# A change to a kernel

A Trainium2 kernel in raw Bass. Each change is traced through the code before it is run; then its result is given, and at the end why.

## The inputs

From the reference program:

~~~python
D_MODEL = 2048
BATCH = 1
SEQ = 256
DEPTH = 2
PE_DIM = 256
ATTN_HEADS = 8
ATTN_HEAD_DIM = 128
ATTN_WIDTH = ATTN_HEADS * ATTN_HEAD_DIM
MOBA_BLOCK = 256
MOBA_TOPK = 3
Q_CHUNK = 128
ROPE_DIM = ATTN_HEAD_DIM // 4
ROPE_THETA = 500000.0
SSD_WIDTH = D_MODEL - ATTN_WIDTH
SSD_HEAD_DIM = 64
SSD_HEADS = SSD_WIDTH // SSD_HEAD_DIM
SSD_GROUPS = 2
SSD_HEADS_PER_GROUP = SSD_HEADS // SSD_GROUPS
SSD_STATE = 128
SSD_CONV = 4
SSD_CHUNK = 256
SSD_CONV_DIM = SSD_WIDTH + 2 * SSD_GROUPS * SSD_STATE
MIX_WIDTH = ATTN_WIDTH + SSD_WIDTH
IN_PROJ_DIM = 3 * ATTN_WIDTH + SSD_WIDTH + SSD_CONV_DIM + SSD_HEADS
D_FF = 5632
FFN_CONV = 3
DEEPNORM_ALPHA = (2 * DEPTH) ** 0.25
DEEPNORM_BETA = (8 * DEPTH) ** -0.25
LN_EPS = 1e-5
RMS_EPS = 1e-6
kernel_name = "hybrid_moba_ssd_convffn_deepnorm"
~~~

The reference program's inputs, by name, type and shape:

~~~text
x: float32 [1, 256, 2048]
p: float32 [2, 1, 256, 256]
positions: int32 [1, 256]
w_in: float32 [2, 2048, 5648]
attn_norm_g: float32 [2, 1024]
ssd_conv_w: float32 [2, 4, 1536]
ssd_conv_b: float32 [2, 1536]
ssd_dt_bias: float32 [2, 16]
ssd_a_log: float32 [2, 16]
ssd_d: float32 [2, 16]
ssd_norm_g: float32 [2, 1024]
w_out: float32 [2, 2048, 2048]
ln1_g: float32 [2, 2048]
ln1_b: float32 [2, 2048]
w_up: float32 [2, 2048, 11264]
ffn_conv_w: float32 [2, 3, 11264]
ffn_conv_b: float32 [2, 11264]
w_down: float32 [2, 5632, 2048]
w_pe_gate: float32 [2, 2048, 2048]
w_pe_proj: float32 [2, 256, 2048]
ln2_g: float32 [2, 2048]
ln2_b: float32 [2, 2048]
~~~

## The kernel

This version passes the check below. Parts that the changes do not touch are left out, as marked.

~~~python
from contextlib import ExitStack
import numpy as np
import concourse.bass as bass
from concourse import mybir
F32 = mybir.dt.float32
F32R = mybir.dt.float32r
I32 = mybir.dt.int32
ACT = mybir.ActivationFunctionType
ALU = mybir.AluOpType
AX_X = mybir.AxisListType.X
P = 128
D_MODEL, SEQ, DEPTH, PE_DIM = 2048, 256, 2, 256
HALVES = SEQ // P
KT = D_MODEL // P
CHUNK = 512
CHUNKS = D_MODEL // CHUNK
HEADS, HD = 8, 128
ATTN_WIDTH = HEADS * HD
SSD_HEADS, SSD_HD, SSD_GROUPS = 16, 64, 2
XBC_TILES, X_TILES, Z_TILES = 12, 8, 8
# ... lines 21 to 24 left out
ALPHA = float((2 * DEPTH) ** 0.25)
LN_EPS, RMS_EPS = 1e-5, 1e-6
# ... lines 27 to 31 left out
U_QK = U_Z + Z_TILES
U_WS = U_QK + 16
# ... lines 34 to 41 left out
UNITS = U_DN2 + FF2 // 4 * CHUNKS
# ... lines 43 to 45 left out
G_QK = G_Z + Z_TILES
G_WS = G_QK + 8
# ... lines 48 to 56 left out
RAW, RING, BANKS = 2, 4, 4
AHEAD = RING - 1
WS_ORDER = [(0, 0), (1, 0), (0, 1), (1, 1), (2, 0), (2, 1), (3, 0), (3, 1)]
MIXES = 2 + HEADS // 2
assert UNITS % RING == 0 and GROUPS % BANKS == 0
C_XW, C_XB, C_SN, C_AN, C_D = 0, 48, 60, 68, 76
C_L1G, C_L1B = 84, 100
C_FW, C_FB = 116, 116 + 3 * 2 * FF_TILES
COLS = C_FB + 2 * FF_TILES
K_ID, K_ONE, K_TRI, K_AMASK, K_SMASK, K_FREQ = 0, 128, 256, 384, 768, 1024
CONSTS = 1040
TWO_PI_PARTS = []
_rest = 2 * np.pi
for _bits in (2 ** -2, 2 ** -9, 2 ** -15, 2 ** -21):
    _part = float(np.floor(_rest / _bits) * _bits)
    TWO_PI_PARTS.append(_part)
    _rest -= _part
TWO_PI_PARTS.append(float(_rest))
ROUND = 1.5 * 2.0 ** 23
V_CHAIN = 1024
G_CHAIN = 256
def build(nc, x_tok, pT, pos, weights, wdt, cols, cols_in, rows, gb, consts, out):
    with ExitStack() as ctx:
        ctx.enter_context(nc.allow_non_contiguous_dma(reason="small parameter rows"))
        place = [(nc.sbuf_base + 31) // 32 * 32]
        def keep(name, shape, dt=F32):
            size = int(np.prod(shape[1:])) * 4
            t = nc.alloc_sbuf_tensor_at(name, shape, dt, offset=place[0])
            place[0] += (size + 31) // 32 * 32
            return t
        hT = keep("hT", [P, KT, 2 * SEQ], F32R)
        acc = keep("acc", [P, HALVES, D_MODEL])
        raw = [keep(f"raw{i}", [P, UNIT]) for i in range(RAW)]
        split = [keep(f"split{i}", [P, 2, UNIT], F32R) for i in range(RING)]
        cst = keep("cst", [P, CONSTS])
        col = keep("col", [P, COLS])
        col_in = keep("col_in", [P, 2 * KT])
        row = keep("row", [P, 32])
        cos = keep("cos", [P, HALVES, 32])
        sin = keep("sin", [P, HALVES, 32])
# ... lines 97 to 103 stand in the diff
        xpad = [keep(f"xpad{i}", [P, 3 + SEQ]) for i in range(2)]
        region = place[0]
        def at(name, kib, shape, dt=F32):
            off = region + int(kib * 1024)
            assert off + int(np.prod(shape[1:])) * 4 <= nc.sbuf_usable_end, name
            return nc.alloc_sbuf_tensor_at(name, shape, dt, offset=off)
        xbT = at("xbT", 0, [P, X_TILES, SEQ])
        bcT = at("bcT", 8, [P, 4, SEQ])
        zs = at("zs", 12, [P, Z_TILES, SEQ])
# ... lines 113 to 120 left out
        sq = [at(f"sq{i}", 65 + i, [P, SEQ]) for i in range(2)]
        rms_s = at("rms_s", 67, [P, SEQ])
        rope = xpad[0][:, 3:3 + SEQ].rearrange("p (a n) -> p a n", a=2)
        tmp = xpad[1][:, 3:3 + SEQ]
        conv = [at(f"conv{i}", 49 + i, [P, SEQ]) for i in range(2)]
        oT = at("oT", 0, [P, HEADS, SEQ])
# ... lines 127 to 144 left out
        gp = [ctx.enter_context(nc.psum_tensor(f"gp{i}", [P, 512], F32)) for i in range(BANKS)]
        xq = [ctx.enter_context(nc.psum_tensor(f"xq{i}", [P, 512], F32)) for i in range(4)]
        ident, ones, tri = cst[:, K_ID:K_ID + P], cst[:, K_ONE:K_ONE + P], cst[:, K_TRI:K_TRI + P]
        amask = cst[:, K_AMASK:K_AMASK + 384]
        smask = cst[:, K_SMASK:K_SMASK + 256]
        def sem(name):
            return ctx.enter_context(nc.semaphore(name))
        raw_in = [sem(f"raw_in{i}") for i in range(RAW)]
        x_in = [sem(f"x_in{c}") for c in range(CHUNKS)]
        pos_in, start_in, par_in, col_in_in, p_in, gb_in, gbl_in, out_in = (sem(n) for n in (
            "pos_in", "start_in", "par_in", "col_in_in", "p_in", "gb_in", "gbl_in", "out_in"))
# ... lines 156 to 162 stand in the diff
        da_ready, acs_mm, acs_ready, acsT_mm, acsT_ready = (sem(n) for n in (
            "da_ready", "acs_mm", "acs_ready", "acsT_mm", "acsT_ready"))
        xconv_done, xsilu_done, zsilu_done, cb_mm, cb_ready, xt_mm, xdt_ready = (sem(n) for n in (
            "xconv_done", "xsilu_done", "zsilu_done", "cb_mm", "cb_ready", "xt_mm", "xdt_ready"))
        row_mm, seg_done, segexp_done, m_done, y_mm, y_read = (sem(n) for n in (
# ... lines 168 to 174 stand in the diff
        prT_mm, prT_ready, o_mm, osq_done, orms_mm, on_done = (sem(n) for n in (
            "prT_mm", "prT_ready", "o_mm", "osq_done", "orms_mm", "on_done"))
        ln_norm, ln_mm, ln_aff, ln_res = (sem(n) for n in ("ln_norm", "ln_mm", "ln_aff", "ln_res"))
        p_hi, p_ready, gate_read = sem("p_hi"), sem("p_ready"), sem("gate_read")
        col_in_set = sem("col_in_set")
        half_done = sem("half_done")
        factors_ready, fin_norm, fin_done = sem("factors_ready"), sem("fin_norm"), sem("fin_done")
        conv_done, silu_done, prod_done, ffhi_done, ff_ready = (sem(n) for n in (
# ... lines 183 to 185 left out
        def _(sp):
# ... lines 187 to 203 left out
            sp.wait_ge(lo_done, DEPTH * UNITS - RAW + 1)
# ... lines 205 to 213 left out
        def _(pool):
# ... lines 215 to 218 left out
            with pool.Fori(0, DEPTH) as l:
                count = [0]
                def link(ins):
                    count[0] += 1
                    ins.then_inc(g_chain, 1)
                    pool.wait_ge(g_chain, G_CHAIN * l + count[0])
# ... lines 225 to 311 left out
        def _(act):
# ... lines 313 to 316 left out
            with act.Fori(0, DEPTH) as l:
                def hi(i, u=None, step=0):
                    more, more_raw = (0, 0) if u is None else (step * u, step // RAW * u)
                    act.wait_ge(raw_in[i % RAW], 16 * (UNITS // RAW * l + more_raw + i // RAW + 1))
                    act.wait_ge(unit_used, UNITS * l + more + i + 1)
                    s.activation(split[i % RING][:, 0, :], raw[i % RAW][:, :], ACT.Copy).then_inc(hi_done, 1)
# ... lines 323 to 333 left out
                for i in range(U_V + 2, U_XBC):
                    if i == U_V + 3:
                        act.wait_ge(ang_done, 1)
                        s.activation(sin[:, :, 0:16], angle[:, 0, :].rearrange("p (h f) -> p h f", f=16), ACT.Sin,
                                     scale=-1.0)
                        s.activation(sin[:, :, 16:32], angle[:, 0, :].rearrange("p (h f) -> p h f", f=16), ACT.Sin)
                        for part in range(2):
                            last = s.activation(cos[:, :, 16 * part:16 * part + 16],
                                                angle[:, 1, :].rearrange("p (h f) -> p h f", f=16), ACT.Sin)
                        last.then_inc(trig_done, 1)
                    if i == U_V + 5:
                        act.wait_ge(par_in, 48 * l + 48)
                        s.activation(wdt_s[:, :, 0:16], wdt_raw[:, :, :], ACT.Copy).then_inc(wdt_hi, 1)
                    hi(i + AHEAD)
                s.activation(row[:, 16:32], row[:, 16:32], ACT.Exp).then_inc(a_exp, 1)
                act.wait_ge(dt_pre, l + 1)
                s.activation(dtx[:, 2, :], dtx[:, 1, :], ACT.Exp, scale=-1.0).then_inc(dt_exp, 1)
# ... lines 351 to 355 left out
                for j in range(Z_TILES):
                    hi(U_Z + j + AHEAD)
                    act.wait_ge(gemm_evac, BANKS + GROUPS * l + G_Z + j + 1)
                    s.activation(zs[:, j, :], zs[:, j, :], ACT.Silu).then_inc(zsilu_done, 1)
                def y_square(j):
                    act.wait_ge(yg_done, X_TILES * l + j + 1)
# ... lines 362 to 371 stand in the diff
                    s.activation(dst[:, h0:h0 + 2, :], xq[3][:, :].rearrange("p (h t) -> p h t", h=2), ACT.Copy
                                 ).then_inc(qkT_ready, 1)
                for h in range(SSD_HEADS):
                    act.wait_ge(seg_done, SSD_HEADS * l + h + 1)
# ... lines 376 to 394 stand in the diff
                    t, st = sco[h % 2], stat[:, h % 2, :]
                    s.activation(t[:, 0:128], t[:, 0:128], ACT.Exp, bias=st[:, 0:1], accum_out=st[:, 2:3])
                    s.activation(t[:, 128:384], t[:, 128:384], ACT.Exp, bias=st[:, 1:2], accum_out=st[:, 3:4]
                                 ).then_inc(exp_done, 1)
                def head_prT(h):
                    act.wait_ge(prT_mm, HEADS * l + h + 1)
                    if h >= 2:
                        act.wait_ge(o_mm, HEADS * l + h - 1)
                    s.activation(prT[h % 2][:, :], xq[1][:, 0:384], ACT.Copy).then_inc(prT_ready, 1)
                def head_out(h):
                    act.wait_ge(o_mm, HEADS * l + h + 1)
                    if h >= 2:
                        act.wait_ge(orms_mm, HEADS * l + h - 1)
                    s.activation(oT[:, h, :], xq[2][:, 0:SEQ], ACT.Copy)
                    s.activation(sq[h % 2][:, :], xq[2][:, 0:SEQ], ACT.Square).then_inc(osq_done, 1)
                for h in range(HEADS):
# ... lines 411 to 416 stand in the diff
                    if h >= 2:
                        head_out(h - 2)
                    if h >= 1:
                        head_prT(h - 1)
                    if h == 5:
# ... lines 422 to 430 stand in the diff
                    act.wait_ge(gemm_evac, BANKS + GROUPS * l + g)
                    for half in range(HALVES):
                        s.activation(emb[:, half, c * CHUNK:(c + 1) * CHUNK], gp[(g + half) % BANKS][:, :], ACT.Copy
                                     ).then_inc(gemm_evac, 1)
                head_out(HEADS - 2)
                head_prT(HEADS - 1)
# ... lines 437 to 444 stand in the diff
                    mix_hi(kt, oT[:, kt:kt + 2, :], 2)
                hi(U_PA + 1 + AHEAD)
                for i in range(U_WA, U_PB - 1):
                    hi(i + AHEAD)
# ... lines 449 to 452 left out
                for i in range(U_PB + 4, U_UP1):
                    c, r = divmod(i - U_GATE, 4)
                    hi(i + AHEAD)
                    if r == 3:
                        act.wait_ge(unit_used, RING + UNITS * l + i + 1)
# ... lines 458 to 466 left out
                for first, tiles, u0, d0 in ((0, FF1, U_UP1, U_DN1), (FF1, FF2, U_UP2, U_DN2)):
# ... lines 468 to 470 left out
                    with act.Fori(0, tiles // 2 - 1) as u:
                        for b in range(2):
                            i = u0 + 2 + 2 * b
                            act.wait_ge(prod_done, FF_TILES * l + 2 * u + (first + b + 3))
                            s.activation(ffT[:, bass.ds(2 * u + b, 1), 0:SEQ].rearrange("p a n -> p (a n)"),
                                         prod[b][:, :], ACT.Copy).then_inc(ffhi_done, 1)
# ... lines 477 to 479 left out
                    last = tiles - 2
                    act.wait_ge(prod_done, FF_TILES * l + first + last + 3)
                    s.activation(ffT[:, last, 0:SEQ], prod[0][:, :], ACT.Copy).then_inc(ffhi_done, 1)
# ... lines 483 to 485 left out
                    act.wait_ge(prod_done, FF_TILES * l + first + last + 4)
                    s.activation(ffT[:, last + 1, 0:SEQ], prod[1][:, :], ACT.Copy).then_inc(ffhi_done, 1)
                    if first == 0:
# ... lines 489 to 491 left out
                        act.wait_ge(unit_used, RING + UNITS * l + U_UP2)
# ... lines 493 to 497 left out
            for half in range(HALVES):
                t = acc[:, half, 0:CHUNK]
                s.activation(t, t, ACT.Identity, scale=ln[:, half, 2:3], bias=ln[:, half, 3:4]).then_inc(fin_norm, 1)
        @block.vector
        def _(dve):
# ... lines 503 to 506 left out
            v.memset(ln[:, :, 2], 1.0)
            v.memset(ln[:, :, 3], 0.0)
            v.memset(col_in[:, KT:2 * KT], 0.0)
            v.memset(col_in[:, 0:KT], 1.0).then_inc(col_in_set, 1)
            start = [0]
            def first(ins):
                start[0] += 1
                ins.then_inc(v_chain, 1)
                dve.wait_ge(v_chain, start[0])
# ... lines 516 to 521 stand in the diff
            first(last)
            first(v.tensor_scalar(ang[:, 3, :], ang[:, 2, :], float(1 / (2 * np.pi)), None, ALU.mult))
            first(v.tensor_scalar(ang[:, 3, :], ang[:, 3, :], ROUND, None, ALU.add))
            first(v.tensor_scalar(ang[:, 3, :], ang[:, 3, :], ROUND, None, ALU.subtract))
            for part in TWO_PI_PARTS:
                first(v.scalar_tensor_tensor(ang[:, 2, :], ang[:, 3, :], -part, ang[:, 2, :], ALU.mult, ALU.add))
            PI = 3.1415925
            first(v.tensor_scalar(angle[:, 0, :], ang[:, 2, :], PI, -PI, ALU.min, ALU.max))
            first(v.tensor_scalar(ang[:, 2, :], ang[:, 2, :], float(np.pi / 2), None, ALU.add))
# ... lines 531 to 533 left out
            with dve.Fori(0, DEPTH) as l:
                count = [start[0]]
                def link(ins):
                    count[0] += 1
                    ins.then_inc(v_chain, 1)
                    dve.wait_ge(v_chain, V_CHAIN * l + count[0])
                def lo(i, u=None, step=0):
                    more = 0 if u is None else step * u
                    dve.wait_ge(hi_done, UNITS * l + more + i + 1)
                    v.tensor_tensor(split[i % RING][:, 1, :], raw[i % RAW][:, :],
                                    split[i % RING][:, 0, :].bitcast(F32), ALU.subtract).then_inc(lo_done, 1)
                def group(g, i, more=0):
                    dve.wait_ge(unit_used, UNITS * l + more + (RING + i + 1))
                    return gp[g % BANKS]
                def sum_parts(g, i, dst, more=0):
                    bank = group(g, i, more)
                    v.tensor_reduce(dst, bank[:, :].rearrange("p (a t) -> p t a", a=2), AX_X, ALU.add
                                    ).then_inc(gemm_evac, 1)
                def normalise(c):
                    for half in range(HALVES):
                        t = acc[:, half, c * CHUNK:(c + 1) * CHUNK]
                        last = v.tensor_scalar(t, t, ln[:, half, 2:3], ln[:, half, 3:4], ALU.mult, ALU.add)
                    last.then_inc(ln_norm, 1)
                def split_hT(n, unit):
                    for kt in range(KT):
                        dve.wait_ge(ln_aff, 2 * KT * l + KT * n + kt + 1)
                        link(v.tensor_copy(hT[:, kt, 0:SEQ], lnf[kt % 2][:, :]))
                        v.tensor_tensor(hT[:, kt, SEQ:2 * SEQ], lnf[kt % 2][:, :], hT[:, kt, 0:SEQ].bitcast(F32),
                                        ALU.subtract).then_inc(hT_ready, 1)
# ... lines 563 to 590 left out
                for half in range(HALVES):
                    t = dtx[:, 0, 16 * half:16 * half + 16]
                    last = v.tensor_tensor(t, t, row[:, 0:16], ALU.add)
# ... lines 594 to 610 left out
                def taps(xp, o, w, n, b):
                    link(v.tensor_scalar(o[:, :], xp[:, 3:3 + SEQ], w(n - 1), b, ALU.mult, ALU.add))
                    for k in range(n - 1):
                        last = v.scalar_tensor_tensor(o[:, :], xp[:, 4 - n + k:4 - n + k + SEQ], w(k), o[:, :],
# ... lines 615 to 618 left out
                for j in range(XBC_TILES):
# ... lines 620 to 624 left out
                    taps(xp, o, lambda k: col[:, C_XW + 4 * j + k:C_XW + 4 * j + k + 1], 4,
                         col[:, C_XB + j:C_XB + j + 1]).then_inc(xconv_done, 1)
                    if j == 3:
                        dve.wait_ge(acs_mm, l + 1)
                        v.tensor_copy(acs[:, :, :], xq[1][:, 0:32].rearrange("p (h n) -> p h n", h=2)
# ... lines 630 to 636 stand in the diff
                    if j in (1, 2):
                        dve.wait_ge(cb_mm, SSD_GROUPS * l + j)
                        v.tensor_copy(cb[:, j - 1, :], xq[j][:, 0:384]).then_inc(cb_ready, 1)
                    if 3 <= j < 7:
                        half, q = (j - 3) // 2, (j - 3) % 2
                        dve.wait_ge(xt_mm, 4 * l + j - 2)
                        bank = xq[3 if j % 2 else 0]
                        v.tensor_tensor(xdt[:, half, CHUNK * q:CHUNK * (q + 1)].rearrange("p (h d) -> p h d", d=SSD_HD),
                                        bank[:, :].rearrange("p (h d) -> p h d", d=SSD_HD),
                                        dtx[:, 10, 16 * half + 8 * q:16 * half + 8 * q + 8].unsqueeze(2)
                                        .to_broadcast([P, 8, SSD_HD]), ALU.mult).then_inc(xdt_ready, 1)
                    lo(U_Z + j + AHEAD)
                def qk_out(c):
                    for half in range(HALVES):
                        if c >= 2:
                            dve.wait_ge(qkT_mm, 8 * l + 2 * c - 2)
                        v.tensor_copy(qk_tok[c % 2][:, half, :], group(G_QK + 2 * c + half, U_QK + 4 * c + 3)[:, :]
                                      ).then_inc(gemm_evac, 1)
                def y_gate(j):
                    dve.wait_ge(y_mm, SSD_HEADS * l + 2 * j + 2)
                    v.scalar_tensor_tensor(tmp, xbT[:, j, :], col[:, C_D + j:C_D + j + 1], xq[1][:, 0:SEQ],
                                           ALU.mult, ALU.add).then_inc(y_read, 1)
# ... lines 659 to 677 stand in the diff
                    dve.wait_ge(row_mm, SSD_HEADS * l + h + 1)
                    if h >= 2:
                        dve.wait_ge(m_done, SSD_HEADS * l + h - 1)
                    v.scalar_tensor_tensor(seg[h % 2][:, 0:256], xq[0][:, 0:256], acs[:, 0, h:h + 1], smask[:, 0:256],
                                           ALU.subtract, ALU.add)
                    v.scalar_tensor_tensor(seg[h % 2][:, 256:384], xq[0][:, 128:256], acs[:, 1, h:h + 1],
                                           smask[:, 0:128], ALU.subtract, ALU.add).then_inc(seg_done, 1)
# ... lines 685 to 699 stand in the diff
                    if h == 0:
                        dve.wait_ge(m_done, SSD_HEADS * l + SSD_HEADS)
                    if h >= 2:
                        dve.wait_ge(prT_mm, HEADS * l + h - 1)
                    v.scalar_tensor_tensor(t[:, :], xq[0][:, 0:384], SCALE, amask, ALU.mult, ALU.add
                                           ).then_inc(sc_read, 1)
                    dve.wait_ge(sc_read, HEADS * l + h + 1)
                    v.tensor_reduce(st[:, 0:1], t[:, 0:128], AX_X, ALU.max, negate=True)
                    v.tensor_reduce(st[:, 1:2], t[:, 128:384], AX_X, ALU.max, negate=True).then_inc(max_done, 1)
                def head_probs(h):
                    t, st = sco[h % 2], stat[:, h % 2, :]
                    dve.wait_ge(exp_done, HEADS * l + h + 1)
                    link(v.reciprocal(st[:, 4:6], st[:, 2:4]))
                    v.tensor_scalar(t[:, 0:128], t[:, 0:128], st[:, 4:5], None, ALU.mult)
                    v.tensor_scalar(t[:, 128:384], t[:, 128:384], st[:, 5:6], None, ALU.mult).then_inc(prob_done, 1)
                def out_rows(g, i, c, half, keep_scale, more=0, dc=None):
                    bank = group(g, i, more)
                    t = (acc[:, half, c * CHUNK:(c + 1) * CHUNK] if dc is None
                         else acc[:, half, bass.ds(dc + c * CHUNK, CHUNK)])
                    if keep_scale:
                        v.scalar_tensor_tensor(t, t, ALPHA, bank[:, :], ALU.mult, ALU.add).then_inc(gemm_evac, 1)
                    else:
                        v.tensor_tensor(t, t, bank[:, :], ALU.add).then_inc(gemm_evac, 1)
                for h in range(HEADS):
                    if h == 3:
                        dve.wait_ge(ln_res, 1 + 4 * CHUNKS * l + 2 * CHUNKS)
                    if h in (3, 4, 6):
                        c = {3: 0, 4: 1, 6: 2}[h]
                        for half in range(HALVES):
# ... lines 729 to 753 stand in the diff
                lo(U_PA + 1 + AHEAD)
                def rows_and_stats(g, i, c, early=None):
                    if early:
                        dve.wait_ge(half_done, 2 * l + early)
                        t = acc[:, 0, c * CHUNK:(c + 1) * CHUNK]
                        v.tensor_tensor(t, t, gp[g % BANKS][:, :], ALU.add).then_inc(gemm_evac, 1)
# ... lines 760 to 766 left out
                    for half in range(HALVES):
                        dve.wait_ge(gemm_evac, BANKS + GROUPS * l + g + half + 1)
                        last = v.bn_stats(bn[:, half, 6 * c:6 * c + 6], acc[:, half, c * CHUNK:(c + 1) * CHUNK])
                    return last
                def norm_factors():
                    v.memset(ln[:, :, 5], 0.0)
                    for half in range(HALVES):
# ... lines 774 to 787 stand in the diff
                        dve.wait_ge(gemm_evac, BANKS + GROUPS * l + G_WA)
                    lo(U_WA + 2 * c + AHEAD)
                    if c:
                        rows_and_stats(G_WA + 2 * c - 2, U_WA + 2 * c - 1, c - 1)
                    lo(U_WA + 2 * c + 1 + AHEAD)
                link(rows_and_stats(G_WA + 6, U_WA + 7, 3, 1))
# ... lines 794 to 797 left out
                def gate_rows(c):
                    for half in range(HALVES):
# ... lines 800 to 806 left out
                        last = v.scalar_tensor_tensor(t, t, ALPHA, gated[half][:, :], ALU.mult, ALU.add)
# ... lines 808 to 815 left out
                for first_pair, tiles, u0, d0, gu, gd in ((0, FF1, U_UP1, U_DN1, G_UP1, G_DN1),
                                                          (FF1, FF2, U_UP2, U_DN2, G_UP2, G_DN2)):
                    with dve.Fori(0, tiles // 2) as u:
                        links = [count[0]]
                        def loop_link(ins):
                            links[0] += 1
                            ins.then_inc(v_chain, 1)
                            dve.wait_ge(v_chain, V_CHAIN * l + 8 * u + links[0])
# ... lines 824 to 868 left out
        def _(pe):
            t = nc.tensor
            def mm_(out_ap, lhsT, rhs, start, stop):
                return t.matmul(out_ap, lhsT, rhs, start=start, stop=stop, skip_group_check=True)
            pe.sem_inc(unit_used, RING)
            pe.wait_ge(start_in, 16)
            with pe.Fori(0, DEPTH) as l:
# ... lines 876 to 881 left out
                def last_unit(i, lhs, kts, g):
                    w = weights_of(i)
                    for half in range(HALVES):
                        bank = gp[(g + half) % BANKS]
                        for n, kt in enumerate(kts):
# ... lines 887 to 891 left out
                            ins = mm_(bank[:, :], a_lo, w_hi, False, n == len(kts) - 1)
# ... lines 893 to 895 left out
                def a_unit(i, lhs, kts, g, first, last, ready=None, u=None, step=0, more=0):
                    w = weights_of(i, u, step)
                    banks = [bank_free(g + half, more) if first else gp[(g + half) % BANKS]
                             for half in range(HALVES)]
                    for n, kt in enumerate(kts):
                        if ready is not None:
                            ready(kt)
                        w_hi, w_lo = (w[:, part, CHUNK * n:CHUNK * (n + 1)] for part in range(2))
                        for half in range(HALVES):
                            a_hi = lhs[:, kt, P * half:P * (half + 1)]
                            a_lo = lhs[:, kt, SEQ + P * half:SEQ + P * (half + 1)]
                            mm_(banks[half][:, :], a_hi, w_hi, first and n == 0, False)
                            mm_(banks[half][:, :], a_hi, w_lo, False, False)
                            ins = mm_(banks[half][:, :], a_lo, w_hi, False, last and n == len(kts) - 1)
                    ins.then_inc(unit_used, 1)
                def b_unit(i, g, u=None, step=0, more=0):
                    w = weights_of(i, u, step)
                    bank = bank_free(g, more)
                    for kt in range(KT):
                        mm_(bank[:, :], w[:, 0, P * kt:P * (kt + 1)], hT[:, kt, :], kt == 0, False)
                        ins = mm_(bank[:, 0:SEQ], w[:, 1, P * kt:P * (kt + 1)], hT[:, kt, 0:SEQ], False, kt == KT - 1)
                    ins.then_inc(unit_used, 1)
                def norm_transpose(n, kt):
# ... lines 919 to 922 left out
                    for half in range(HALVES):
                        ins = t.transpose(xq[kt % 4][:, P * half:P * (half + 1)],
# ... lines 925 to 939 left out
                for half in range(HALVES):
                    for kt in range(KT):
                        mm_(xq[0][:, 32 * half:32 * half + 32], hT[:, kt, P * half:P * (half + 1)], wdt_s[:, kt, :],
                            kt == 0, False)
                        ins = mm_(xq[0][:, 32 * half:32 * half + 16], hT[:, kt, SEQ + P * half:SEQ + P * (half + 1)],
                                  wdt_s[:, kt, 0:16], False, kt == KT - 1)
                ins.then_inc(dt_mm, 1)
                for j in range(XBC_TILES):
                    if j == 2:
# ... lines 949 to 952 left out
                        mm_(xq[1][:, 16:32], tri, da[1], False, True).then_inc(acs_mm, 1)
                    if j == 5:
                        pe.wait_ge(acs_ready, l + 1)
                        for half in range(HALVES):
                            ins = t.transpose(xq[2][0:16, P * half:P * (half + 1)], acs[:, half, :], ident)
                        ins.then_inc(acsT_mm, 1)
                    b_unit(U_XBC + j, G_XBC + j)
                for j in range(Z_TILES):
                    if j in (1, 2):
                        g = j - 1
                        if g == 0:
                            pe.wait_ge(xsilu_done, XBC_TILES * l + XBC_TILES)
                            pe.wait_ge(acsT_ready, l + 1)
                        mm_(xq[j][:, 0:256], bcT[:, g, 0:P], bcT[:, 2 + g, :], True, True)
                        mm_(xq[j][:, 256:384], bcT[:, g, P:SEQ], bcT[:, 2 + g, P:SEQ], True, True).then_inc(cb_mm, 1)
                    if 3 <= j < 7:
# ... lines 969 to 971 left out
                        for n in range(4):
                            ins = t.transpose(xq[3 if j % 2 else 0][:, P * n:P * (n + 1)], xbT[:, 4 * q + n, P * half:P * (half + 1)],
                                              ident)
                        ins.then_inc(xt_mm, 1)
                    b_unit(U_Z + j, G_Z + j)
                def decay_row(h):
                    if h:
# ... lines 979 to 986 stand in the diff
                        pe.wait_ge(xdt_ready, 4 * l + 4)
                    elif h % 2 == 0:
                        pe.wait_ge(y_read, X_TILES * l + h // 2)
                    pe.wait_ge(m_done, SSD_HEADS * l + h + 1)
                    p0 = SSD_HD * (h % 2)
                    mm_(xq[1][p0:p0 + SSD_HD, 0:SEQ], xdt[:, 0, SSD_HD * h:SSD_HD * (h + 1)], mm[h % 2][:, 0:256],
# ... lines 993 to 1003 stand in the diff
                        pe.wait_ge(qkT_ready, 8 * l + 2 * c + b)
                    for n in range(2):
                        for half in range(HALVES):
                            ins = t.transpose(xq[3][:, SEQ * n + P * half:SEQ * n + P * (half + 1)],
                                              qk_tok[c % 2][:, half, HD * (2 * b + n):HD * (2 * b + n + 1)], ident)
                    ins.then_inc(qkT_mm, 1)
                for h in range(SSD_HEADS):
# ... lines 1011 to 1018 stand in the diff
                           h % 4 == 3)
                y_head(SSD_HEADS - 2)
                y_head(SSD_HEADS - 1)
                def scores(h):
                    if h == 0:
                        pe.wait_ge(seg_done, SSD_HEADS * l + SSD_HEADS)
                    else:
                        pe.wait_ge(sc_read, HEADS * l + h)
# ... lines 1027 to 1031 left out
                    mm_(xq[0][:, 128:384], qT[:, h, P:SEQ], kT[:, h, :], True, True).then_inc(sc_mm, 1)
                def prob_transposes(h):
                    if h:
                        pe.wait_ge(prT_ready, HEADS * l + h)
                    pe.wait_ge(prob_done, HEADS * l + h + 1)
                    for n in range(3):
                        ins = t.transpose(xq[1][:, P * n:P * (n + 1)], sco[h % 2][:, P * n:P * (n + 1)], ident)
                    ins.then_inc(prT_mm, 1)
                def values(h):
# ... lines 1041 to 1047 stand in the diff
                        ).then_inc(o_mm, 1)
                def out_sums(h):
# ... lines 1050 to 1056 stand in the diff
                    if h >= 1:
# ... lines 1058 to 1065 stand in the diff
                        out_sums(h - 3)
# ... lines 1067 to 1073 stand in the diff
                prob_transposes(HEADS - 1)
                out_sums(HEADS - 3)
                pe.wait_ge(p_ready, l + 1)
                embed(U_PA, G_PA)
                values(HEADS - 1)
# ... lines 1079 to 1084 stand in the diff
                for r in range(7):
                    a_unit(U_WA + r, hT, range(4 * (r % 2), 4 * (r % 2) + 4), G_WA + 2 * (r // 2), r % 2 == 0,
                           r % 2 == 1, pair_ready if r < 2 else None)
                last_unit(U_WA + 7, hT, range(4, 8), G_WA + 6)
                for n in range(2):
# ... lines 1090 to 1096 left out
                for first, tiles, u0, d0, gu, gd in ((0, FF1, U_UP1, U_DN1, G_UP1, G_DN1),
# ... lines 1098 to 1101 left out
                    def down(i, c, r, deep, u=None, ready=False):
                        kts = range(4 * r, 4 * r + 4)
                        more, gmore = (0, 0) if u is None else (12, 4 * u)
                        if ready:
                            pe.wait_ge(ff_ready, FF_TILES * l + first + 4 * r + 4)
# ... lines 1107 to 1126 left out
def kernel(**inputs):
# ... lines 1128 to 1167 left out
        c[:, C_FB:COLS] = a["ffn_conv_b"][l].reshape(2, FF_TILES, P).transpose(2, 1, 0).reshape(P, -1)
        rows[l, :, 0:16] = a["ssd_dt_bias"][l]
        rows[l, :, 16:32] = a["ssd_a_log"][l]
    consts = np.zeros((P, CONSTS), np.float32)
    i = np.arange(P)
    consts[:, K_ID:K_ID + P] = np.eye(P)
    consts[:, K_ONE:K_ONE + P] = 1.0
    consts[:, K_TRI:K_TRI + P] = i[:, None] <= i[None, :]
    hidden = np.float32(-3e38)
    query_key = np.where(i[None, :] <= i[:, None], np.float32(0), hidden)
    consts[:, K_AMASK:K_AMASK + P] = query_key
    consts[:, K_AMASK + 2 * P:K_AMASK + 3 * P] = query_key
    consts[:, K_SMASK:K_SMASK + P] = query_key.T
    consts[:, K_FREQ:K_FREQ + 16] = np.float32(1.0) / (np.float32(500000.0) ** (np.arange(0, 32, 2, dtype=np.float32)
# ... lines 1182 to 1209 left out
~~~

## The check

Each version is built for the chip and then run in the instruction-level simulator with its race detector on. The run must end, and the outputs must be finite and agree with the reference within bounds. A version can fail by a data race, a semaphore race, a deadlock, NaN or inf, wrong values, a read of memory that it has not written, or a refusal by the build. The simulator fills memory that was never written with NaN and refuses most reads of bytes that still belong to an earlier tile.

## Change 1, to the kernel above

~~~diff
--- before.py
+++ after.py
@@ -97,7 +97,8 @@
         dtx = keep("dtx", [P, 12, 32])
         angle = dtx[:, 8:10, :]
         acs = keep("acs", [P, HALVES, 16])
-        acsT = keep("acsT", [16, SEQ])
+        acsT = keep("acsT", [48, SEQ], F32R)
+        pick = keep("pick", [48, 16], F32R)
         stat = keep("stat", [P, 2, 8])
         bn = keep("bn", [P, HALVES, 6 * CHUNKS])
         ln = keep("ln", [P, HALVES, 6])
@@ -156,7 +157,7 @@
         hi_done, lo_done, unit_used = sem("hi_done"), sem("lo_done"), sem("unit_used")
         gemm_evac = sem("gemm_evac")
         hT_ready, mixhi_done, mix_ready = sem("hT_ready"), sem("mixhi_done"), sem("mix_ready")
-        v_chain, a_chain, g_chain = sem("v_chain"), sem("a_chain"), sem("g_chain")
+        v_chain, g_chain = sem("v_chain"), sem("g_chain")
         ang_done, trig_done = sem("ang_done"), sem("trig_done")
         wdt_hi, wdt_ready, dt_mm, dt_pre, dt_exp, a_exp = (sem(n) for n in (
             "wdt_hi", "wdt_ready", "dt_mm", "dt_pre", "dt_exp", "a_exp"))
@@ -168,7 +169,7 @@
             "row_mm", "seg_done", "segexp_done", "m_done", "y_mm", "y_read"))
         yg_done, ysq_done, yrms_mm, yrms_read, yn_done = (sem(n) for n in (
             "yg_done", "ysq_done", "yrms_mm", "yrms_read", "yn_done"))
-        orms_read, root_done = sem("orms_read"), sem("root_done")
+        orms_read, root_done, spread_mm = sem("orms_read"), sem("root_done"), sem("spread_mm")
         rope_done, qkT_mm, qkT_ready = sem("rope_done"), sem("qkT_mm"), sem("qkT_ready")
         sc_mm, sc_read, max_done, exp_done, prob_done = (sem(n) for n in (
             "sc_mm", "sc_read", "max_done", "exp_done", "prob_done"))
@@ -362,10 +363,8 @@
                     if j >= 2:
                         act.wait_ge(yrms_mm, X_TILES * l + j - 1)
                     s.activation(sq[j % 2][:, :], zs[:, j, :], ACT.Square).then_inc(ysq_done, 1)
-                def inverse_root(n):
-                    s.activation(tmp, rms_s[:, :], ACT.Ln).then_inc(a_chain, 1)
-                    act.wait_ge(a_chain, 3 * l + n + 1)
-                    s.activation(tmp, tmp, ACT.Exp, scale=-0.5).then_inc(root_done, 1)
+                def mix_hi(kt, src, tiles=4):
+                    s.activation(hT[:, kt:kt + tiles, 0:SEQ], src, ACT.Copy).then_inc(mixhi_done, 1)
                 def qkT_evac(c, b):
                     act.wait_ge(qkT_mm, 8 * l + 2 * c + b + 1)
                     dst, h0 = (kT if c % 2 else qT), 4 * (c // 2) + 2 * b
@@ -376,19 +375,15 @@
                     s.activation(seg[h % 2][:, :], seg[h % 2][:, :], ACT.Exp).then_inc(segexp_done, 1)
                     if h >= 3 and h % 2:
                         y_square(h // 2 - 1)
-                    if h == 11:
-                        act.wait_ge(yrms_read, SSD_GROUPS * l + 1)
-                        inverse_root(0)
                     if h == 10:
                         act.wait_ge(ln_res, 1 + 4 * CHUNKS * l + 2 * CHUNKS)
                     if h >= 6 and h % 4 >= 2:
                         qkT_evac((h - 6) // 4, h % 4 - 2)
                     hi(U_QK + h + AHEAD)
-                def mix_hi(kt, src, tiles=4):
-                    s.activation(hT[:, kt:kt + tiles, 0:SEQ], src, ACT.Copy).then_inc(mixhi_done, 1)
-                act.wait_ge(yn_done, X_TILES * l + 4)
-                act.wait_ge(unit_used, RING + UNITS * l + U_WS)
-                mix_hi(8, zs[:, 0:4, :])
+                    if h == SSD_HEADS - 1:
+                        act.wait_ge(unit_used, RING + UNITS * l + U_WS - 1)
+                        act.wait_ge(yn_done, X_TILES * l + 4)
+                        mix_hi(8, zs[:, 0:4, :])
                 y_square(X_TILES - 1)
                 def head_exp(h):
                     act.wait_ge(max_done, HEADS * l + h + 1)
@@ -411,6 +406,7 @@
                     head_exp(h)
                     if h == 1:
                         act.wait_ge(yn_done, X_TILES * l + 8)
+                        act.wait_ge(unit_used, RING + UNITS * l + U_WS)
                         mix_hi(12, zs[:, 4:8, :])
                     if h in (1, 2):
                         qkT_evac(3, h - 1)
@@ -422,9 +418,6 @@
                         act.wait_ge(p_in, 16 * l + 16)
                         s.activation(p_s[:, :, 0:SEQ], p_raw[:, :, :], ACT.Copy).then_inc(p_hi, 1)
                     hi(U_WS + h + AHEAD)
-                    if h == 0:
-                        act.wait_ge(yrms_read, SSD_GROUPS * l + 2)
-                        inverse_root(1)
                 def emb_evac(c):
                     unit, g = (U_PA + c, G_PA + 2 * c) if c < 2 else (U_PB + c - 2, G_PB + 2 * c - 4)
                     act.wait_ge(unit_used, RING + UNITS * l + unit + 1)
@@ -437,8 +430,6 @@
                 hi(U_PA + AHEAD)
                 head_out(HEADS - 1)
                 emb_evac(0)
-                act.wait_ge(orms_read, l + 1)
-                inverse_root(2)
                 emb_evac(1)
                 for kt in range(0, HEADS, 2):
                     act.wait_ge(on_done, HEADS * l + kt + 2)
@@ -516,6 +507,8 @@
             dve.wait_ge(pos_in, 16)
             first(v.tensor_copy(ang[:, 5, 0:2], posi[:, :]))
             dve.wait_ge(start_in, 16)
+            for p0 in (0, 32):
+                v.tensor_copy(pick[p0:p0 + 16, :], ident[p0:p0 + 16, p0:p0 + 16])
             for half in range(HALVES):
                 last = v.tensor_scalar(ang[:, 2, half * 16:half * 16 + 16], cst[:, K_FREQ:K_FREQ + 16],
                                        ang[:, 5, half:half + 1], None, ALU.mult)
@@ -630,7 +623,9 @@
                                       ).then_inc(acs_ready, 1)
                     if j == 6:
                         dve.wait_ge(acsT_mm, l + 1)
-                        v.tensor_copy(acsT[:, :], xq[2][0:16, 0:SEQ]).then_inc(acsT_ready, 1)
+                        link(v.tensor_copy(acsT[0:16, :], xq[2][0:16, 0:SEQ]))
+                        v.tensor_tensor(acsT[32:48, :], xq[2][0:16, 0:SEQ], acsT[0:16, :].bitcast(F32), ALU.subtract
+                                        ).then_inc(acsT_ready, 1)
                     lo(U_XBC + j + AHEAD)
                 for j in range(Z_TILES):
                     sum_parts(G_Z + j, U_Z + j, zs[:, j, :])
@@ -659,19 +654,33 @@
                     dve.wait_ge(y_read, X_TILES * l + j + 1)
                     dve.wait_ge(zsilu_done, Z_TILES * l + j + 1)
                     v.tensor_tensor(zs[:, j, :], zs[:, j, :], tmp, ALU.mult).then_inc(yg_done, 1)
-                def inverse_root(n):
-                    dve.wait_ge(root_done, 3 * l + n + 1)
-                    link(v.scalar_tensor_tensor(rms_s[:, :], rms_s[:, :], -0.5, tmp, ALU.mult, ALU.mult))
-                    link(v.tensor_tensor(rms_s[:, :], rms_s[:, :], tmp, ALU.mult))
-                    link(v.scalar_tensor_tensor(rms_s[:, :], rms_s[:, :], 1.5, tmp, ALU.add, ALU.mult))
+                def inverse_root():
+                    link(v.tensor_scalar(ln[:, :, 5].bitcast(I32), ln[:, :, 4].bitcast(I32), 1, None,
+                                         ALU.arith_shift_right))
+                    link(v.tensor_scalar(ln[:, :, 2].bitcast(I32), ln[:, :, 5].bitcast(I32), -1.0, float(0x5f3759df),
+                                         ALU.mult, ALU.add))
+                    for _ in range(3):
+                        link(v.scalar_tensor_tensor(ln[:, :, 5], ln[:, :, 2], -0.5, ln[:, :, 4], ALU.mult, ALU.mult))
+                        link(v.tensor_tensor(ln[:, :, 5], ln[:, :, 5], ln[:, :, 2], ALU.mult))
+                        link(v.scalar_tensor_tensor(ln[:, :, 2], ln[:, :, 5], 1.5, ln[:, :, 2], ALU.add, ALU.mult))
+                def mean_square(bank, width):
+                    return v.tensor_scalar(ln[:, :, 4], bank[:, SEQ:SEQ + HALVES], 1.0 / width, RMS_EPS,
+                                           ALU.mult, ALU.add)
+                def root_diagonal():
+                    inverse_root()
+                    for half in range(HALVES):
+                        last = v.tensor_scalar(rms_s[:, P * half:P * (half + 1)], ident, ln[:, half, 2:3], None, ALU.mult)
+                    last.then_inc(root_done, 1)
+                def y_root(g):
+                    dve.wait_ge(yrms_mm, X_TILES * l + 4 * g + 4)
+                    mean_square(xq[2], 512).then_inc(yrms_read, 1)
+                    dve.wait_ge(yrms_read, SSD_GROUPS * l + g + 1)
+                    root_diagonal()
                 def y_norm(g):
-                    dve.wait_ge(yrms_mm, X_TILES * l + 4 * g + 4)
-                    v.tensor_scalar(rms_s[:, :], xq[2][:, 0:SEQ], 1.0 / 512, RMS_EPS, ALU.mult, ALU.add
-                                    ).then_inc(yrms_read, 1)
-                    inverse_root(g)
+                    dve.wait_ge(spread_mm, 3 * l + g + 1)
                     for j in range(4 * g, 4 * g + 4):
-                        v.scalar_tensor_tensor(zs[:, j, :], zs[:, j, :], col[:, C_SN + j:C_SN + j + 1], rms_s[:, :],
-                                               ALU.mult, ALU.mult).then_inc(yn_done, 1)
+                        v.scalar_tensor_tensor(zs[:, j, :], zs[:, j, :], col[:, C_SN + j:C_SN + j + 1],
+                                               xq[2][:, 0:SEQ], ALU.mult, ALU.mult).then_inc(yn_done, 1)
                 for h in range(SSD_HEADS):
                     if h and h % 4 == 0:
                         qk_out(h // 4 - 1)
@@ -685,15 +694,17 @@
                     if h >= 3 and h % 2:
                         y_gate(h // 2 - 1)
                     if h == 11:
+                        y_root(0)
+                    if h == 12:
                         y_norm(0)
                     lo(U_QK + h + AHEAD)
-                qk_out(3)
                 def mix_lo(kt, src, m, tiles=4):
                     dve.wait_ge(mixhi_done, MIXES * l + m + 1)
                     v.tensor_tensor(hT[:, kt:kt + tiles, SEQ:2 * SEQ], src, hT[:, kt:kt + tiles, 0:SEQ]
                                     .bitcast(F32), ALU.subtract).then_inc(mix_ready, 1)
+                mix_lo(8, zs[:, 0:4, :], 0)
                 y_gate(X_TILES - 1)
-                mix_lo(8, zs[:, 0:4, :], 0)
+                qk_out(3)
                 def head_scores(h):
                     t, st = sco[h % 2], stat[:, h % 2, :]
                     dve.wait_ge(sc_mm, HEADS * l + h + 1)
@@ -729,25 +740,28 @@
                             out_rows(G_WS + 2 * c + half, U_WS + h - 1, c, half, True)
                     head_scores(h)
                     if h == 1:
+                        y_norm(1)
+                    head_probs(h)
+                    if h == 0:
+                        y_root(1)
+                    if h == 1:
                         mix_lo(12, zs[:, 4:8, :], 1)
-                    head_probs(h)
                     if h == 6:
                         dve.wait_ge(p_hi, l + 1)
                         v.tensor_tensor(p_s[:, :, SEQ:2 * SEQ], p_raw[:, :, :], p_s[:, :, 0:SEQ].bitcast(F32),
                                         ALU.subtract).then_inc(p_ready, 1)
                     lo(U_WS + h + AHEAD)
-                    if h == 0:
-                        y_norm(1)
                 for half in range(HALVES):
                     out_rows(G_WS + 6 + half, U_WS + 7, 3, half, True)
                 lo(U_PA + AHEAD)
                 dve.wait_ge(orms_mm, HEADS * l + HEADS)
-                v.tensor_scalar(rms_s[:, :], xq[3][:, 0:SEQ], 1.0 / ATTN_WIDTH, RMS_EPS, ALU.mult, ALU.add
-                                ).then_inc(orms_read, 1)
-                inverse_root(2)
+                mean_square(xq[3], ATTN_WIDTH).then_inc(orms_read, 1)
+                dve.wait_ge(orms_read, l + 1)
+                root_diagonal()
+                dve.wait_ge(spread_mm, 3 * l + 3)
                 for h in range(HEADS):
-                    v.scalar_tensor_tensor(oT[:, h, :], oT[:, h, :], col[:, C_AN + h:C_AN + h + 1], rms_s[:, :],
-                                           ALU.mult, ALU.mult).then_inc(on_done, 1)
+                    v.scalar_tensor_tensor(oT[:, h, :], oT[:, h, :], col[:, C_AN + h:C_AN + h + 1],
+                                           xq[3][:, 0:SEQ], ALU.mult, ALU.mult).then_inc(on_done, 1)
                     if h >= 3 and h % 2:
                         mix_lo(h - 3, oT[:, h - 3:h - 1, :], 2 + h // 2 - 1, 2)
                 mix_lo(HEADS - 2, oT[:, HEADS - 2:HEADS, :], MIXES - 1, 2)
@@ -774,14 +788,7 @@
                         last = v.bn_aggr(ln[:, half, 0:2], bn[:, half, :])
                     link(last)
                     link(v.tensor_scalar(ln[:, :, 4], ln[:, :, 1], LN_EPS, None, ALU.add))
-                    link(v.tensor_scalar(ln[:, :, 5].bitcast(I32), ln[:, :, 4].bitcast(I32), 1, None,
-                                         ALU.arith_shift_right))
-                    link(v.tensor_scalar(ln[:, :, 2].bitcast(I32), ln[:, :, 5].bitcast(I32), -1.0, float(0x5f3759df),
-                                         ALU.mult, ALU.add))
-                    for _ in range(3):
-                        link(v.scalar_tensor_tensor(ln[:, :, 5], ln[:, :, 2], -0.5, ln[:, :, 4], ALU.mult, ALU.mult))
-                        link(v.tensor_tensor(ln[:, :, 5], ln[:, :, 5], ln[:, :, 2], ALU.mult))
-                        link(v.scalar_tensor_tensor(ln[:, :, 2], ln[:, :, 5], 1.5, ln[:, :, 2], ALU.add, ALU.mult))
+                    inverse_root()
                     link(v.scalar_tensor_tensor(ln[:, :, 3], ln[:, :, 0], -1.0, ln[:, :, 2], ALU.mult, ALU.mult))
                 for c in range(CHUNKS):
                     if c == 0:
@@ -979,8 +986,10 @@
                         pe.wait_ge(seg_done, SSD_HEADS * l + h)
                     else:
                         pe.wait_ge(xdt_ready, 4 * l + 4)
-                    mm_(xq[0][:, 0:SEQ], ident[0:16, h:h + 1].to_broadcast([16, P]), acsT[:, :], True, True
-                        ).then_inc(row_mm, 1)
+                    for p0 in (0, 32):
+                        head = pick[p0:p0 + 16, h:h + 1].to_broadcast([16, P])
+                        ins = mm_(xq[0][:, 0:SEQ], head, acsT[p0:p0 + 16, :], p0 == 0, p0 == 32)
+                    ins.then_inc(row_mm, 1)
                 def y_head(h):
                     if h == 0:
                         pe.wait_ge(cb_ready, SSD_GROUPS * l + 2)
@@ -993,11 +1002,19 @@
                         True, False)
                     mm_(xq[1][p0:p0 + SSD_HD, P:SEQ], xdt[:, 1, SSD_HD * h:SSD_HD * (h + 1)], mm[h % 2][:, 256:384],
                         False, True).then_inc(y_mm, 1)
+                def token_sums(bank, squares, start, stop):
+                    for half in range(HALVES):
+                        ins = mm_(bank[:, SEQ + half:SEQ + half + 1], squares[:, P * half:P * (half + 1)], ones[:, 0:1],
+                                  start, stop)
+                    return ins
                 def y_sums(j):
                     if j == 4:
-                        pe.wait_ge(yrms_read, SSD_GROUPS * l + 1)
+                        pe.wait_ge(yn_done, X_TILES * l + 4)
                     pe.wait_ge(ysq_done, X_TILES * l + j + 1)
-                    mm_(xq[2][:, 0:SEQ], ones, sq[j % 2][:, :], j % 4 == 0, j % 4 == 3).then_inc(yrms_mm, 1)
+                    token_sums(xq[2], sq[j % 2], j % 4 == 0, j % 4 == 3).then_inc(yrms_mm, 1)
+                def spread(bank, n):
+                    pe.wait_ge(root_done, 3 * l + n + 1)
+                    mm_(bank[:, 0:SEQ], ones, rms_s[:, :], True, True).then_inc(spread_mm, 1)
                 def qk_transposes(c, b):
                     pe.wait_ge(rope_done, 8 * l + 2 * c + 2)
                     if c or b:
@@ -1011,8 +1028,12 @@
                     if h >= 2:
                         y_head(h - 2)
                     decay_row(h)
-                    if h >= 4 and h % 2 == 0:
+                    if h in (4, 6, 8, 10):
                         y_sums(h // 2 - 2)
+                    if h == 12:
+                        spread(xq[2], 0)
+                    if h in (13, 14):
+                        y_sums(h - 9)
                     if h >= 6 and h % 4 >= 2:
                         qk_transposes((h - 6) // 4, h % 4 - 2)
                     a_unit(U_QK + h, hT, range(4 * (h % 4), 4 * (h % 4) + 4), G_QK + 2 * (h // 4), h % 4 == 0,
@@ -1041,7 +1062,7 @@
                     if h:
                         pe.wait_ge(osq_done, HEADS * l + h)
                     else:
-                        pe.wait_ge(yrms_read, SSD_GROUPS * l + 2)
+                        pe.wait_ge(yn_done, X_TILES * l + 8)
                     pe.wait_ge(prT_ready, HEADS * l + h + 1)
                     mm_(xq[2][:, 0:SEQ], v_tok[:, 0, HD * h:HD * (h + 1)], prT[h % 2][:, 0:256], True, False)
                     mm_(xq[2][:, P:SEQ], v_tok[:, 1, HD * h:HD * (h + 1)], prT[h % 2][:, 256:384], False, True
@@ -1050,7 +1071,11 @@
                     if h == 0:
                         pe.wait_ge(qkT_ready, 8 * l + 8)
                     pe.wait_ge(osq_done, HEADS * l + h + 1)
-                    mm_(xq[3][:, 0:SEQ], ones, sq[h % 2][:, :], h == 0, h == HEADS - 1).then_inc(orms_mm, 1)
+                    token_sums(xq[3], sq[h % 2], h == 0, h == HEADS - 1).then_inc(orms_mm, 1)
+                def last_y_sums(kt):
+                    if kt == 10:
+                        y_sums(X_TILES - 2)
+                        y_sums(X_TILES - 1)
                 for h in range(HEADS):
                     if h >= 2:
                         values(h - 2)
@@ -1058,8 +1083,7 @@
                         prob_transposes(h - 1)
                     scores(h)
                     if h == 1:
-                        y_sums(X_TILES - 2)
-                        y_sums(X_TILES - 1)
+                        spread(xq[2], 1)
                     if h in (1, 2):
                         qk_transposes(3, h - 1)
                     if h >= 3:
@@ -1067,7 +1091,8 @@
                     c, part = WS_ORDER[h]
                     if h in (0, 2):
                         pe.wait_ge(mix_ready, MIXES * l + part + 1)
-                    a_unit(U_WS + h, hT, range(8 + 4 * part, 12 + 4 * part), G_WS + 2 * c, part == 0, part == 1)
+                    a_unit(U_WS + h, hT, range(8 + 4 * part, 12 + 4 * part), G_WS + 2 * c, part == 0, part == 1,
+                           last_y_sums if h == 0 else None)
                 def embed(i, g):
                     a_unit(i, p_s, range(2), g, True, True)
                 values(HEADS - 2)
@@ -1079,6 +1104,7 @@
                 out_sums(HEADS - 2)
                 out_sums(HEADS - 1)
                 embed(U_PA + 1, G_PA + 2)
+                spread(xq[3], 2)
                 def pair_ready(kt):
                     if kt % 2 == 0:
                         pe.wait_ge(mix_ready, MIXES * l + 3 + kt // 2)
~~~

### Trace

Step 1. Hunks in order.
- `acsT` becomes `[48, SEQ]` F32R; `pick` `[48, 16]` F32R is new.
- `a_chain` is dropped and `spread_mm` added.
- ACT: `inverse_root` leaves with its waits on `yrms_read` and `orms_read`. `mix_hi(8, ...)` moves into h = 15, and a `unit_used` wait is added before `mix_hi(12, ...)`.
- DVE start: two copies fill `pick`.
- DVE j = 6: `acsT[0:16]` takes the high part, `acsT[32:48]` the low part.
- DVE: `inverse_root`, `mean_square`, `root_diagonal` and `y_root` use `ln` columns 2, 4, 5, `rms_s`, and xq[2] or xq[3] columns 256:258; `y_norm` reads xq[2] columns 0:256.
- DVE order: `y_root(0)` at h = 11, `y_norm(0)` at h = 12, `mix_lo` before `y_gate(7)` and `qk_out(3)`; `y_root(1)` and `y_norm(1)` in heads 0 and 1.
- DVE output norm reads xq[3]; `norm_factors` calls the shared root.
- PE: `decay_row` is two matmuls; `token_sums`, `spread` and `last_y_sums` are new; the places of `y_sums` change.

Step 2. Who writes `pick` before it is read? `pick[p0:p0 + 16, :]` is copied from `ident[p0:p0+16, p0:p0+16]`, after `start_in`. For p0 = 32 that is the block at (32, 32), an identity. The later chained `first(last)` on DVE follows both copies, and PE reads only after `xdt_ready`, incremented by DVE far later. Rows 16 to 31 of `pick` and `acsT` are never written or read. Closed.

Step 3. The split of `acsT`. The copy rounds `xq[2][0:16, 0:256]` to F32R; `link` orders it before the subtract. The subtract has one PSUM input and one SBUF input, output at partition 32. Only one tensor is from PSUM, so the two-PSUM-input trap does not apply. Sum of the two products gives row h of high plus low.

Step 4. `decay_row` issues K = 16 matmuls at partitions 0 and 32, both into `xq[0][:, 0:SEQ]`, with nothing between them. Start is True for the first and False for the second, so the accumulation arithmetic is right. Is the bank access legal? The Trainium skill's page "PSUM — Partial Sum Buffer" says two TensorE writes from different row tiles into one bank and quadrant can raise `PSUM_COLLISION`. Here the row groups are 0 and 32, with 256 columns. This is a hazard of kind B on the chip. Whether the simulator's detector treats two ordered instructions of one queue this way is not shown. It stays open as a possible failure.

Step 5. `spread`: `rms_s` is diag(r0) beside diag(r1), each `ident` times `ln[:, half, 2:3]`. Ones transposed times it gives r[t] on every partition. DVE writes `rms_s`, increments `root_done`, PE waits 3l+n+1. Indices 0, 1, 2 occur in order. `spread_mm` likewise counts to 3 per layer. `rms_s` is rewritten for n = 1 only after DVE passed `spread_mm` for n = 0. Closed.

Step 6. Waits around the group sums. PE h = 10 issues `y_sums(3)`; DVE h = 11 waits `yrms_mm` 8l+4, then increments `root_done`. PE h = 12 runs `decay_row(12)` first, then `spread`, so DVE h = 12, which needs row 13, goes on and `y_norm(0)` reads xq[2]. PE h = 13 `y_sums(4)` waits `yn_done` 8l+4 and `ysq_done` 8l+5; the latter comes from ACT h = 11. PE h = 14 `y_sums(5)` needs `y_square(5)` of ACT h = 13, whose `y_gate(5)` needs y heads up to 11, issued at PE h = 13. `y_square(7)` waits `yrms_mm` 8l+6, met by `y_sums(5)`. No cycle.

Step 7. `mix_hi(8, ...)` at ACT h = 15 waits `RING + UNITS * l + U_WS - 1`, so unit U_WS-2 (PE h = 14) is finished. The remaining QK unit h = 15 reads kt 12 to 15, while the write covers kt 8 to 11. `mix_hi(12, ...)` waits `RING + UNITS * l + U_WS` as well, so unit U_WS-1 is finished. PE unit U_WS waits `mix_ready`, and `last_y_sums` at kt = 10 then needs `y_gate(7)`, which DVE issues after `mix_lo`. No deadlock is seen.

Step 8. `ln` as scratch: final factors in columns 2 and 3 are recomputed by `norm_factors` before the next normalise. The uses of the previous factors lie partly in left-out lines; the `ln_res` wait at ACT h = 10 suggests the earlier norm is done by then. Nothing printed contradicts it.

Step 9. Written bits in `token_sums`. The lines are `for half in range(HALVES)` and `mm_(bank[:, SEQ + half:SEQ + half + 1], ..., start, stop)`. Run for group 0, bank xq[2]:
- j = 0, half 0, start True: all bits of the bank cleared, column 256 written and its bit set.
- j = 0, half 1, start True: all bits of the bank cleared again, column 256's included; column 257 written and its bit set.
- j = 1, half 0, start False: the bit of column 256 is clear, so the product overwrites the j = 0 sum.
- j = 1, half 1, start False: the bit is set, so it adds.
- j = 2 and 3: both columns add.

The same PSUM page states that `first_mm` clears the whole 2 KiB bank on the written quadrants, and that two open groups in one bank cannot both use it. Does anything restore the loss? `spread` comes after the read, and `skip_group_check=True` suppresses a group check. No line re-adds j = 0.

Step 10. Effect. Tokens 0 to 127 get a mean square from tiles 1, 2, 3 still divided by 512: about 3/4 of the true value, so a root about 15 percent too large. Group 1 loses j = 4 the same way. For xq[3], h = 0 is lost from eight heads, giving roughly 7 percent in the attention norm. Tokens 128 to 255 get correct factors themselves. The values are finite and positive, so no NaN arises. Both layers carry it.

Step 11. The Newton root: `ln[:, :, 4]` is positive through RMS_EPS, the shift and the magic constant are those used for layer norm, and three iterations suffice. The chain increments are counted by `link`: three calls of 11 are added per layer and nine old links removed, and the passing code's total against 1024 is far from full as far as printed.

Step 12. Weighing. The lost first squares are certain on every schedule and shift half the tokens well beyond rounding. The row-tile collision in `decay_row` would be met earlier if the detector models it, but that is only possible. The forecast is finite wrong values.

Verdict before the run: it gives wrong values (chance of passing: 4 in 100).

### Result

The version failed with a data race.

~~~text
PsumBankConflict: PSUM bank conflict (core 0): PE WRITE(xq0) and the earlier PE WRITE(xq0) both use PSUM bank 4, partitions 0-31, and nothing orders them: the earlier instruction is PE instruction #954 and engine PE is only synchronized with PE instructions through #921. PSUM collision: two Tensor Engine matmuls from different row tiles (stationary operands at SBUF partitions 0 and 32, tiling mode 32x128) write the same PSUM bank quadrant (partitions 0-127 and 0-127) without ordering. The PE array runs different row tiles of one tiling mode concurrently; on trn2 this is NRT error 1004 (PSUM_COLLISION) at 4 or more fp32 columns per matmul and silently wrong sums at 1-2 columns.
Prior Instruction I-6134 :  PE Matmult wait:S[xdt_ready]>=R[PE_tmp_6131] out=[dt.float32@xq0_set:[[512, 128], [1, 256]]] in=[dt.float32r@acsT_65_set:[[256, 16], [1, 256]], dt.float32r@pick_66_set:[[16, 16], [0, 128]]] start_tensor_calc=True stop_tensor_calc=False tile_size=(32, 128) tile_position=(0, 0) 
Current Instruction I-6135 :  PE Matmult out=[dt.float32@xq0_set:[[512, 128], [1, 256]]] in=[dt.float32r@acsT_65_set+8192:[[256, 16], [1, 256]], dt.float32r@pick_66_set+512:[[16, 16], [0, 128]]] start_tensor_calc=False stop_tensor_calc=True tile_size=(32, 128) tile_position=(32, 0)  update:S[row_mm]++1
~~~

## Trying a fix

Step 4 found it: instructions I-6134 and I-6135, tile positions (0, 0) and (32, 0), write xq0 unordered. One 48-row matmul, with rows 16 to 31 set to zero, removes the second row tile. Step 9's certain slip, the second start in `token_sums`, is mended too.

~~~diff
--- before.py
+++ after.py
@@ -508,6 +508,7 @@
             first(v.tensor_copy(ang[:, 5, 0:2], posi[:, :]))
             dve.wait_ge(start_in, 16)
-            for p0 in (0, 32):
-                v.tensor_copy(pick[p0:p0 + 16, :], ident[p0:p0 + 16, p0:p0 + 16])
+            v.tensor_scalar(acsT[0:32, :], cst[0:32, 0:SEQ], 0.0, None, ALU.mult)
+            v.tensor_copy(pick[0:32, :], ident[0:32, 0:16])
+            v.tensor_copy(pick[32:48, :], ident[32:48, 32:48])
             for half in range(HALVES):
                 last = v.tensor_scalar(ang[:, 2, half * 16:half * 16 + 16], cst[:, K_FREQ:K_FREQ + 16],
@@ -987,8 +988,6 @@
                     else:
                         pe.wait_ge(xdt_ready, 4 * l + 4)
-                    for p0 in (0, 32):
-                        head = pick[p0:p0 + 16, h:h + 1].to_broadcast([16, P])
-                        ins = mm_(xq[0][:, 0:SEQ], head, acsT[p0:p0 + 16, :], p0 == 0, p0 == 32)
-                    ins.then_inc(row_mm, 1)
+                    mm_(xq[0][:, 0:SEQ], pick[:, h:h + 1].to_broadcast([48, P]), acsT[:, :], True, True
+                        ).then_inc(row_mm, 1)
                 def y_head(h):
                     if h == 0:
@@ -1006,5 +1005,5 @@
                     for half in range(HALVES):
                         ins = mm_(bank[:, SEQ + half:SEQ + half + 1], squares[:, P * half:P * (half + 1)], ones[:, 0:1],
-                                  start, stop)
+                                  start and half == 0, stop)
                     return ins
                 def y_sums(j):
~~~

One matmul per decay row leaves no pair of row tiles. The zeros come from finite constants before `first(last)`, so rows 16 to 31 add 0, and no count or space changes. In `token_sums` the first start clears both columns' bits and the second column overwrites. The risks are the build's handling of 48 contraction rows and an unseen use of the `ln` scratch columns; neither looks strong, so a pass is likelier. Chance of passing: 77 in 100.

The patched version passed the check.

The run confirms the patch as a whole; no run tested the `token_sums` hunk alone, and the patched version was not run on a chip. It cures the collision, since the sum over rows now happens inside one instruction. The split of `acsT` stays, and what is given up is the second small matmul in favour of one over 48 rows, 16 of them zero. No wait is added.

## Why change 1 failed

The deciding rule is in the message and on the Trainium skill's PSUM page: two TensorE writes from different row tiles of one tiling mode may not be in one bank quadrant together, and TensorE queue order does not keep them apart. The kernel before the change issued a single matmul per row, over `ident[0:16, h:h + 1]` and `acsT[:, :]`, so there was no second row tile. By the page and the message, a chip would be harmed as well: 256 fp32 columns are far above the 4 at which error 1004 appears.

A second fault lay behind this one by the same page's zero-region rule, though no run showed it: a matmul with `first_mm` clears the written bits of the whole bank on its quadrants. With the start only at `half == 0`, the second column finds its bit clear and overwrites, and the first column keeps its bit for the next tile.

The trace in hindsight. Step 4 found the pair and the page, then left it open: "Whether the simulator's detector treats two ordered instructions of one queue this way is not shown." Queue order was taken as possible protection. The Trainium skill's TensorE page says that matmuls in distinct row groups run concurrently, and the printed loop has no wait between them, so the hazard holds on every schedule. Step 12 therefore underrated it as "only possible", and the verdict of wrong values named a fault that comes later: the pair is met at `decay_row(0)`, before any `y_sums`.

Step 11 miscounts: it omits the new `link` at `acsT[0:16, :]`. Per layer 33 + 1 links come and 9 go, a net 25.

Steps 9 and 10 stand by the PSUM page's zero-region rule, though no run reached them.

To carry over. Whenever two matmuls of one tiling mode run from different row tiles, as when one small-K matmul is split over several 32-partition row groups, check that they do not write the same PSUM bank quadrant without a wait that covers the earlier one, or an explicit drain, between them; order on the TensorE queue and a correct start/stop pair do not protect them.
